# A change to a kernel

A Trainium2 kernel in Tile. Each change is traced through the code before it is run; then its result is given, and at the end why.

## The inputs

From the reference program:

~~~python
D_MODEL = 1024
BATCH = 1
SEQ = 512
DEPTH = 2
N_EVEN = (DEPTH + 1) // 2
N_ODD = DEPTH // 2
MLA_HEADS = 8
MLA_Q_RANK = 384
MLA_KV_RANK = 256
MLA_NOPE = 64
MLA_ROPE = 32
MLA_V = 64
MLA_QK = MLA_NOPE + MLA_ROPE
Q_BLOCK = 128
RET_HEADS = 8
RET_DK = 64
RET_DV = 64
RET_CHUNK = 128
RET_DECAY_BASE = 5.0
GLA_HEADS = 4
GLA_DK = 128
GLA_DV = 256
GLA_GATE_RANK = 16
GLA_TAU = 16.0
GLA_CHUNK = 64
D_FF = 2816
CONV_W = 3
ROPE_THETA = 10000.0
EPS = 1e-6
EVEN_SPLIT = (MLA_Q_RANK, MLA_KV_RANK, MLA_ROPE,
              RET_HEADS * RET_DK, RET_HEADS * RET_DK, RET_HEADS * RET_DV, RET_HEADS * RET_DV)
EVEN_IN = MLA_Q_RANK + MLA_KV_RANK + MLA_ROPE + 2 * RET_HEADS * RET_DK + 2 * RET_HEADS * RET_DV
EVEN_OUT = MLA_HEADS * MLA_V + RET_HEADS * RET_DV
ODD_SPLIT = (GLA_HEADS * GLA_DK, GLA_HEADS * GLA_DK, GLA_HEADS * GLA_DV, GLA_HEADS * GLA_DV,
             GLA_GATE_RANK, GLA_GATE_RANK)
ODD_OUT = GLA_HEADS * GLA_DV
D_MIX = D_MODEL
FOX_HEADS = 8
N_GROUPS = 4
def setup_inputs(seed=0):
    out = dict(first_inputs(seed))
    for name, value in second_inputs(seed + 1).items():
        if name != "x":
            out[name + "_2"] = value
    return out
def setup_inputs(seed=0):
    import zlib
    import numpy as np
    out = dict(_drawn_inputs(seed))
    spreads = {}
    factors = {'mla_q_norm': 8.0,
     'mla_kv_norm': 8.0,
     'mla_q_head_norm': 8.0,
     'mla_k_head_norm': 8.0,
     'ret_out_norm': 13.175,
     'gla_b_gate_fwd': 2.996,
     'gla_b_gate_bwd': 3.142,
     'gla_out_norm': 12.255,
     'ffn_conv_b': 2.75,
     's5_a_re_2': 64.0,
     's5_a_im_2': 31.928,
     's5_log_dt_2': 36.304,
     's5_b_re_2': 45.888,
     's5_b_im_2': 49.872,
     's5_c_re_2': 48.296,
     's5_c_im_2': 51.496,
     's5_b_glu_2': 200.0,
     'mlstm_conv_b_2': 48.455,
     'mlstm_i_bias_2': 64.0,
     'moe_b_group_2': 27.109,
     'moe_b_expert_2': 27.149,
     'ffn_norm': 4.205}
    for name, (base, spread) in spreads.items():
        noise = np.random.default_rng([zlib.crc32(name.encode()), seed]).standard_normal(out[name].shape)
        drawn = base * np.exp(spread * noise) if base else spread * noise
        out[name] = jnp.asarray(drawn.astype(out[name].dtype))
    for name, factor in factors.items():
        out[name] = (out[name] * factor).astype(out[name].dtype)
    return out
~~~

## The kernel

This version passes the check below. Parts that the changes do not touch are left out, as marked.

~~~python
# ... lines 1 to 4 stand in the diff
from concourse import mybir
F32 = mybir.dt.float32
F32R = mybir.dt.float32r
BF16 = mybir.dt.bfloat16
I32 = mybir.dt.int32
ACT = mybir.ActivationFunctionType
ALU = mybir.AluOpType
AX = mybir.AxisListType
PSUM = bass.MemoryType.PSUM
P = 128
S = 512
NH = 12
class Packed:
    def __init__(self, ap):
        self.ap = ap
class Ctx:
    def __init__(self, tc, ctx):
        self.tc, self.nc = tc, tc.nc
        nc = tc.nc
        E = ctx.enter_context
        self.gconst = self.const = E(tc.tile_pool(name="gconst", bufs=1))
        self.res = E(tc.tile_pool(name="res", bufs=8))
        self.rings = [(E(tc.tile_pool(name="wp", bufs=2)), 2, 2)]
        self.nw = 0
        self.nl = 0
        self.nc2 = 0
        self.ident = self.const.tile([P, P], F32, name="ident")
        nc.vector.memset(self.ident, 0.0)
        nc.gpsimd.affine_select(out=self.ident, in_=self.ident, pattern=[[-1, P]], compare_op=ALU.not_equal,
                                fill=1.0, base=0, channel_multiplier=1)
        self.ones = self.const.tile([P, P], F32, name="ones")
        nc.vector.memset(self.ones, 1.0)
        self.ps = E(tc.tile_pool(name="ps", bufs=1, space=PSUM))
        self.epsc = {}
        self.phases = self.spans = None
        self.turns = True
    def pool(self, stack, name, bufs, **kw):
        return stack.enter_context(self.tc.tile_pool(name=name, bufs=bufs, reuse_waits="tile", **kw))
    def start_turns(self, nw, nc2):
        self.nw, self.nc2 = nw, nc2
    def span(self, name, nu=0, keep=False):
        if self.phases and not keep:
            self.phases.close()
            self.phases = None
        if self.spans:
            self.spans.close()
        self.spans = ExitStack()
        del self.rings[1:]
        if nu:
            self.up, self.nu = self.pool(self.spans, name + "u", nu), nu
    def phase(self, name, units=0):
        if self.phases:
            self.phases.close()
        self.phases = ExitStack()
        self.const, self.small = (self.pool(self.phases, name + n, i, side="right") for n, i in (("c", 1), ("s", 2)))
        if units:
            self.up, self.nu = self.pool(self.phases, name + "u", units, side="right"), units
# ... lines 62 to 65 left out
    def u(self, name, shape=None, dt=F32):
        return self.up.tile([P, 512], dt, tag="u", name=name, bufs=self.nu)
    def x(self, name):
        return self.res.tile([P, 512], F32, tag="x", name=name, bufs=8)
    def h(self, name):
        return self.res.tile([P, 512], F32, tag="h", name=name, bufs=4)
# ... lines 72 to 74 left out
        return self.ps.tile([P, 512], F32, tag=tag, name=tag, bufs=2)
# ... lines 76 to 83 left out
    def load(self, src, bufs=1, eng=None):
        if isinstance(src, Packed):
            return src.ap
        self.nl += 1
        t = self.const.tile(list(src.shape), src.dtype, name=f"c{self.nl}")
# ... lines 89 to 96 left out
    def wraw(self, name):
        pool, br, _ = self.rings[-1]
        return pool.tile([P, 2048], F32, tag="wraw", name=name, bufs=br)
# ... lines 100 to 102 left out
        raw = pool.tile([P, 2048], F32, tag="wraw", name="wraw", bufs=br)
        nc.sync.dma_start(raw[:, :n], src)
        hi = pool.tile([P, 2048], F32R, tag="whi", name="whi", bufs=bh)
# ... lines 106 to 113 left out
        return hi, lo
    def mm3(self, out, ahi, alo, bhi, blo, first, last):
        nc = self.nc
        nc.tensor.matmul(out, ahi, bhi, start=first, stop=False)
        nc.tensor.matmul(out, ahi, blo, start=False, stop=False)
        nc.tensor.matmul(out, alo, bhi, start=False, stop=last)
    def mm3_all(self, out, a, b):
        nc, n = self.nc, len(a)
        for k in range(n):
            nc.tensor.matmul(out, a[k][0], b[k][0], start=k == 0, stop=False)
            nc.tensor.matmul(out, a[k][1], b[k][0], start=False, stop=False)
        for k in range(n):
            nc.tensor.matmul(out, a[k][0], b[k][1], start=False, stop=k == n - 1)
    def rsqrt(self, v, n, name="rs"):
        nc = self.nc
        p = v.shape[0]
        ii = self.small.tile([P, 64], I32, tag="rsi", name="rsi")
        r = self.small.tile([P, 64], F32, tag="rsr" + name, name="rsr")
        a = self.small.tile([P, 64], F32, tag="rsa", name="rsa")
        h = self.small.tile([P, 64], F32, tag="rsh", name="rsh")
        ii, r, a, h = ii[:p, :n], r[:p, :n], a[:p, :n], h[:p, :n]
        nc.vector.tensor_scalar(out=ii, in0=v.bitcast(I32), scalar1=1, scalar2=None, op0=ALU.logical_shift_right)
        nc.vector.tensor_scalar(out=r.bitcast(I32), in0=ii, scalar1=-1.0, scalar2=float(0x5F3759DF),
                                op0=ALU.mult, op1=ALU.add)
        nc.vector.tensor_scalar(out=h, in0=v, scalar1=-0.5, scalar2=None, op0=ALU.mult)
        for _ in range(3):
            nc.vector.tensor_tensor(out=a, in0=r, in1=r, op=ALU.mult)
            nc.vector.tensor_tensor(out=a, in0=a, in1=h, op=ALU.mult)
            nc.vector.scalar_tensor_tensor(out=r, in0=a, scalar=1.5, in1=r, op0=ALU.add, op1=ALU.mult)
        return r
    def copy(self, out, in_):
        self.nc2 += 1
        if self.nc2 % 2 or not self.turns:
            self.nc.scalar.activation(out=out, in_=in_, func=ACT.Copy)
        else:
            self.nc.vector.tensor_copy(out=out, in_=in_)
    def rsqrt_wide(self, ps, scale, eps):
        nc = self.nc
        v, r, t = self.u("rwv"), self.u("rwr"), self.u("rwt")
        nc.scalar.activation(out=r, in_=ps, func=ACT.Ln, scale=scale, bias=self.eps(eps))
        nc.vector.tensor_scalar(out=v, in0=ps, scalar1=scale, scalar2=eps, op0=ALU.mult, op1=ALU.add)
        nc.scalar.activation(out=r, in_=r, func=ACT.Exp, scale=-0.5)
        nc.vector.tensor_tensor(out=t, in0=r, in1=r, op=ALU.mult)
        nc.vector.scalar_tensor_tensor(out=t, in0=t, scalar=-0.5, in1=v, op0=ALU.mult, op1=ALU.mult)
        nc.vector.scalar_tensor_tensor(out=r, in0=t, scalar=1.5, in1=r, op0=ALU.add, op1=ALU.mult)
        return r
    def silu2(self, x):
        t = self.u("sl")
        self.nc.scalar.activation(out=t, in_=x, func=ACT.Tanh, scale=0.5)
        self.nc.vector.scalar_tensor_tensor(out=x, in0=t, scalar=1.0, in1=x, op0=ALU.add, op1=ALU.mult)
    def sumsq_add(self, acc, src, first):
        nc = self.nc
        if first:
            nc.scalar.activation(out=acc, in_=src, func=ACT.Square)
        else:
            t = self.u("sq")
            nc.scalar.activation(out=t, in_=src, func=ACT.Square)
# ... lines 171 to 178 stand in the diff
        r, v, a = (self.small.tile([P, 4], F32, tag="rms" + i, name="rms" + i) for i in "rva")
        self.nc.scalar.activation(out=r, in_=ps, func=ACT.Sqrt, scale=1.0 / n, bias=self.eps(eps))
        V.tensor_scalar(out=v, in0=ps, scalar1=-0.5 / n, scalar2=-0.5 * eps, op0=ALU.mult, op1=ALU.add)
        V.reciprocal(out=r, in_=r)
        V.tensor_tensor(out=a, in0=r, in1=r, op=ALU.mult)
        V.tensor_tensor(out=a, in0=a, in1=v, op=ALU.mult)
        V.scalar_tensor_tensor(out=r, in0=a, scalar=1.5, in1=r, op0=ALU.add, op1=ALU.mult)
        return r
    def row_bcast(self, cols, name):
        nc = self.nc
        d = self.u("diag")
        for t in range(4):
            nc.vector.tensor_scalar(out=d[:, t * P:(t + 1) * P], in0=self.ident, scalar1=cols[:, t:t + 1],
                                    scalar2=None, op0=ALU.mult)
        ps = self.tr()
        nc.tensor.matmul(ps, self.ones, d, start=True, stop=True)
        o = self.u(name)
        nc.scalar.activation(out=o, in_=ps, func=ACT.Copy)
        return o
    def split_into(self, hi, lo, src, scale=None, eng=None):
        nc = self.nc
        if scale is None:
            nc.scalar.activation(out=hi, in_=src, func=ACT.Copy)
            (eng or nc.vector).tensor_tensor(out=lo, in0=src, in1=hi.bitcast(F32), op=ALU.subtract)
        else:
            nc.scalar.activation(out=hi, in_=src, func=ACT.Copy, scale=scale)
            nc.vector.scalar_tensor_tensor(out=lo, in0=src, scalar=scale, in1=hi.bitcast(F32), op0=ALU.mult,
                                           op1=ALU.subtract)
def weave(*parts):
    live = [[g, n, 0] for g, n in parts]
    while live:
        p = min(live, key=lambda p: p[2] / p[1])
        p[2] += 1
        try:
            next(p[0])
        except StopIteration:
            live.remove(p)
def chain(*gens):
    for g in gens:
        yield from g
def split_g(K, xT, g):
    xh, xl = [], []
    for k in range(8):
        h, l = K.ur("xh"), K.ur("xl")
        K.split_into(h, l, xT[k], g[:, k:k + 1])
        xh.append(h)
# ... lines 225 to 234 stand in the diff
        K.sumsq_add(acc, xT[k], k == 0)
    xs = split_g(K, xT, g)
    K.sumsq_add(acc, xT[7], False)
    return *xs, K.rms_cols(acc, 1024, 1e-6)
def ffn(K, xT, w_up, conv_w, conv_b, w_down, norm_g, tag, beside=None):
    nc = K.nc
    K.phase(tag)
    g, cb = K.load(norm_g), K.load(conv_b)
    cw = K.load(conv_w).rearrange("p (f c) -> p f c", c=3)
    xh, xl, rc = norm_split(K, xT, g)
    rb = K.row_bcast(rc, "rb")
    eng = nc.vector if beside else None
    beside = beside() if beside else iter(())
    for half in range(2):
        hh, hl = [], []
        for j in range(11):
            f = half * 11 + j
            wh, wl = K.weight(w_up[f], 2048, eng or (nc.gpsimd if f < 2 else None))
            wh = wh.rearrange("p (k c n) -> p k c n", k=8, c=2)
            wl = wl.rearrange("p (k c n) -> p k c n", k=8, c=2)
            pg, pv = K.mm(), K.sc()
            for c, ps in ((0, pg), (1, pv)):
                for k in range(8):
                    K.mm3(ps, wh[:, k, c, :], wl[:, k, c, :], xh[k], xl[k], k == 0, k == 7)
            gt = K.u("gt")
            nc.vector.tensor_tensor(out=gt, in0=pg, in1=rb, op=ALU.mult)
            y = K.u("y")
            nc.scalar.activation(out=y, in_=gt, func=ACT.Identity, scale=cw[:, f, 1:2], bias=cb[:, f:f + 1])
            nc.vector.scalar_tensor_tensor(out=y[:, 1:512], in0=gt[:, 0:511], scalar=cw[:, f, 0:1], in1=y[:, 1:512],
                                           op0=ALU.mult, op1=ALU.add)
            nc.vector.scalar_tensor_tensor(out=y[:, 0:511], in0=gt[:, 1:512], scalar=cw[:, f, 2:3], in1=y[:, 0:511],
                                           op0=ALU.mult, op1=ALU.add)
            nc.scalar.activation(out=y, in_=y, func=ACT.Silu)
            v = K.u("v")
            nc.vector.tensor_tensor(out=v, in0=pv, in1=rb, op=ALU.mult)
            nc.vector.tensor_tensor(out=v, in0=v, in1=y, op=ALU.mult)
            h, l = (K.small.tile([P, 512], F32R, tag="hh", name=n, bufs=NH) if j < NH // 2 else K.ur(n) for n in ("hh", "hl"))
            K.split_into(h, l, v)
            hh.append(h)
            hl.append(l)
            if f > 0:
                next(beside, None)
        for d in range(8):
            wh, wl = K.weight(w_down[half, d], 1408, eng)
            wh = wh[:, :1408].rearrange("p (k n) -> p k n", k=11)
            wl = wl[:, :1408].rearrange("p (k n) -> p k n", k=11)
            ps = (K.mm, K.sc)[d % 2]()
            for k in range(11):
                K.mm3(ps, wh[:, k, :], wl[:, k, :], hh[k], hl[k], k == 0, k == 10)
            nc.vector.tensor_tensor(out=xT[d], in0=xT[d], in1=ps, op=ALU.add)
            next(beside, None)
    for _ in beside:
        pass
def lay_up(w):
    return np.ascontiguousarray(w.reshape(8, P, 2, 22, P).transpose(3, 1, 0, 2, 4)).reshape(22, P, 2048)
def lay_down(w):
# ... lines 291 to 307 left out
    nc.scalar.activation(out=cos, in_=ab, func=ACT.Sin, scale=-1.0, bias=K.eps(float(np.float32(np.pi / 2)))[0:ab.shape[0]])
def rope_tables(K, pos, inv):
    nc = K.nc
    c = K.const
    p = K.load(pos)
    iv = K.load(inv)
    pf = c.tile([P, 4], F32, name="pf")
    nc.vector.tensor_copy(out=pf, in_=p)
    sin, cos = c.tile([P, 4, 48], F32, name="sin"), c.tile([P, 4, 48], F32, name="cos")
    ang, ki = K.u("ang")[:, :192], K.u("ki", dt=I32)[:, :192]
    kf, ab = K.u("kf")[:, :192], K.u("ab")[:, :192]
    for t in range(4):
        nc.vector.tensor_scalar(out=ang[:, t * 48:(t + 1) * 48], in0=iv, scalar1=pf[:, t:t + 1], scalar2=None, op0=ALU.mult)
    sincos(K, sin.rearrange("p a b -> p (a b)"), cos.rearrange("p a b -> p (a b)"), ang, (ki, kf, ab))
    return sin, cos
def proj_T(K, src, n, nk, xh, xl):
    wh, wl = src if isinstance(src, tuple) else K.weight(src, nk * n * P)
    wh = wh[:, :nk * n * P].rearrange("p (k n) -> p k n", k=nk)
    wl = wl[:, :nk * n * P].rearrange("p (k n) -> p k n", k=nk)
    for j in range(n):
        ps = K.mm()
        for k in range(nk):
            K.mm3(ps, wh[:, k, j * P:(j + 1) * P], wl[:, k, j * P:(j + 1) * P], xh[k], xl[k], k == 0, k == nk - 1)
        yield ps
def proj_N(K, src, n, xh, xl):
    nk = len(xh)
    wh, wl = K.weight(src, nk * n)
    wh = wh[:, :nk * n].rearrange("p (k n) -> p k n", k=nk)
    wl = wl[:, :nk * n].rearrange("p (k n) -> p k n", k=nk)
    for t in range(4):
        s = slice(t * P, (t + 1) * P)
        ps = K.mm()[:, :n]
        for k in range(nk):
            K.mm3(ps, xh[k][:, s], xl[k][:, s], wh[:, k, :], wl[:, k, :], k == 0, k == nk - 1)
        yield t, ps
def proj_few(K, src, n, xh, xl):
    wh, wl = (w[:, :8 * n].rearrange("p (k n) -> p k n", k=8) for w in K.weight(src, 8 * n))
    ps = K.mm()[:n]
    for k in range(8):
        K.mm3(ps, wh[:, k, :], wl[:, k, :], xh[k], xl[k], k == 0, k == 7)
    return ps
def bc(ap, n):
    return ap.unsqueeze(2).to_broadcast([ap.shape[0], ap.shape[1], n])
def layer0(K, xT, A, late):
    nc = K.nc
    K.phase("l0")
    c = K.const
    small = K.small
    AD, MU, SU = ALU.add, ALU.mult, ALU.subtract
    V, G = nc.vector, nc.gpsimd
    g = K.load(A["mix_g"])
    ghq, ghk = K.load(A["q_head"]), K.load(A["k_head"])
    go = c.tile([P, 4], F32, name="go")
    V.tensor_scalar(out=go, in0=K.load(A["ret_norm"]), scalar1=0.5, scalar2=None, op0=MU)
    gq, gkv = K.load(A["q_norm"]), K.load(A["kv_norm"])
    w_c0 = K.weight(A["w_c"][0], 1024, V)
# ... lines 364 to 369 stand in the diff
    V.tensor_copy(out=rc, in_=rc0)
    sin, cos = rope_tables(K, A["pos"], A["inv"])
    cqh, cql, ckh, ckl = [], [], [], []
    accq, acck = c.tile([P, 512], F32, name="accq"), c.tile([P, 512], F32, name="acck")
    krT = c.tile([32, 512], F32, name="krT")
    def low_rank():
        for j in range(5):
            ps, = proj_T(K, A["w_c"][j] if j else w_c0, 1, 8, xh, xl)
            h, l = K.ur("ch"), K.ur("cl")
            gg = gq[:, j:j + 1] if j < 3 else gkv[:, j - 3:j - 2]
            K.split_into(h, l, ps, gg)
            K.sumsq_add(accq if j < 3 else acck, ps, j in (0, 3))
            (cqh if j < 3 else ckh).append(h)
            (cql if j < 3 else ckl).append(l)
# ... lines 384 to 390 stand in the diff
        for b in range(2):
            for t, ps in proj_N(K, A[("w_rq", "w_rk")[which]][b], 256, xh, xl):
                tabs = rtab[which][:, t]
                p4 = ps.rearrange("p (h b) -> p h b", b=32)
                xc, xs, xr = (K.u(n)[:, :256] for n in ("xc", "xs", "xr"))
                for o, tab in ((xc, tabs[:, 0]), (xs, tabs[:, 1])):
                    V.tensor_tensor(out=o.rearrange("p (h b) -> p h b", b=32), in0=p4, in1=tab.unsqueeze(1).to_broadcast([P, 8, 32]), op=MU)
                c4, s4, r4 = (o.rearrange("p (h a b) -> p h a b", a=2, b=32) for o in (xc, xs, xr))
                G.tensor_tensor(out=r4[:, :, 0], in0=c4[:, :, 0], in1=s4[:, :, 1], op=SU)
                x = G.tensor_tensor(out=r4[:, :, 1], in0=c4[:, :, 1], in1=s4[:, :, 0], op=AD)
                if t == 1:
                    first.setdefault("rotation", x.ins)
                pt = K.tr()
                for j in range(2):
                    nc.tensor.transpose(pt[:, j * P:(j + 1) * P], xr[:, j * P:(j + 1) * P], K.ident)
                for j in range(2):
                    d = dst[2 * b + j]
                    if which:
                        for i, r in enumerate((slice(0, 64), slice(64, P))):
                            K.copy(d[i][r, t * P:(t + 1) * P], pt[r, j * P:(j + 1) * P])
                    else:
                        K.copy(d[:, t * P:(t + 1) * P], pt[:, j * P:(j + 1) * P])
                yield
    def ret_values():
        for b in range(2):
            for t, ps in proj_N(K, A["w_rv"][b], 256, xh, xl):
                x = nc.scalar.activation(out=rv[t][:, b * 256:(b + 1) * 256], in_=ps, func=ACT.Copy, scale=rc[:, t:t + 1])
                first.setdefault("value", x.ins)
                yield
    def ret_gates():
        for b in range(2):
            for ps in proj_T(K, A["w_rg"][b], 2, 8, xh, xl):
                o = K.u("sg")
                V.tensor_tensor(out=o, in0=ps, in1=rb, op=MU)
                K.silu2(o)
                sg.append(o)
                yield
    rtab = [c.tile([P, 4, 2, 32], F32, name=f"rtab{i}") for i in range(2)]
    for t in range(4):
        for i, tab in enumerate((cos, sin)):
# ... lines 431 to 442 stand in the diff
    nc.scalar.activation(out=y, in_=th, func=ACT.Exp, scale=-float(np.log(2.0)))
    V.tensor_scalar(out=sr, in0=y, scalar1=1.0 / 9, scalar2=1.0 / 8, op0=MU, op1=AD)
    for i in range(7, 0, -1):
        V.tensor_tensor(out=sr, in0=sr, in1=y, op=MU)
        V.tensor_scalar(out=sr, in0=sr, scalar1=1.0 / i, scalar2=None, op0=AD)
    V.tensor_tensor(out=sr, in0=sr, in1=y, op=MU)
    V.tensor_scalar(out=sr, in0=sr, scalar1=-1.0, scalar2=None, op0=MU)
    V.tensor_scalar(out=un, in0=y, scalar1=-1.0, scalar2=1.0, op0=MU, op1=AD)
    V.tensor_scalar(out=un, in0=un, scalar1=1e-19, scalar2=None, op0=ALU.max)
    nc.scalar.activation(out=lg, in_=un, func=ACT.Ln)
    V.tensor_scalar(out=msk, in0=y, scalar1=0.0625, scalar2=None, op0=ALU.is_lt)
    V.copy_predicated(lg, msk, sr)
    it = small.tile([P, 896], I32, tag="D", name="it")
    G.iota(it, pattern=[[1, 896]], base=-384, channel_multiplier=-1)
    dp, dm = c.tile([P, 896], F32, name="dp"), c.tile([P, 896], F32, name="dm")
    G.tensor_scalar(out=dp, in0=it, scalar1=0.0, scalar2=None, op0=ALU.max)
    G.tensor_scalar(out=dm, in0=it, scalar1=-1.0, scalar2=0.0, op0=MU, op1=ALU.max)
    bo = c.tile([P, P], F32, name="bo")
    V.memset(bo, 0.0)
    V.memset(bo[0:64, 0:64], 1.0)
    V.memset(bo[64:128, 64:128], 1.0)
    ones = [None] * 8
    ah, al = list(ones), list(ones)
    sg = []
    def retention():
        for pair in range(4):
            Ds = []
            for h in (2 * pair, 2 * pair + 1):
                D = small.tile([P, 896], F32, tag="D", name="D")
                with K.tc.issue_after(first["rotation"]):
                    G.tensor_scalar(out=D, in0=dp, scalar1=lg[:, h:h + 1], scalar2=None, op0=MU)
                V.scalar_tensor_tensor(out=D, in0=dm, scalar=lg[:, 8 + h:9 + h], in1=D, op0=MU, op1=AD)
                with K.tc.issue_after(first["value"]):
                    nc.scalar.activation(out=D, in_=D, func=ACT.Exp)
                Ds.append(D)
            po = K.sm()
            for k in range(4):
                At = []
                for i in range(2):
                    ps = K.sc()
                    nc.tensor.matmul(ps, rkT[pair][i][:, k * P:(k + 1) * P], rqT[pair], start=True, stop=True)
                    a = K.u("At")
                    V.tensor_tensor(out=a, in0=ps, in1=Ds[i][:, 384 - 128 * k:896 - 128 * k], op=MU)
                    At.append(a)
                yield
                for i in range(2):
                    h = 2 * pair + i
                    nc.tensor.matmul(po[i * 64:(i + 1) * 64, :], rv[k][:, h * 64:(h + 1) * 64], At[i], start=k == 0, stop=k == 3)
            s2 = K.u("s2")
            nc.scalar.activation(out=s2, in_=po, func=ACT.Square)
            yield
            pn = K.mm()
            nc.tensor.matmul(pn, bo, s2, start=True, stop=True)
            r = K.rsqrt_wide(pn, 1.0 / 64, 1e-6)
            o = K.u("ro")
            V.scalar_tensor_tensor(out=o, in0=po, scalar=go[:, pair:pair + 1], in1=sg[pair], op0=MU, op1=MU)
            V.tensor_tensor(out=o, in0=o, in1=r, op=MU)
# ... lines 500 to 506 stand in the diff
        o = c.tile([P, 4], F32, name="s" + nm)
        V.tensor_tensor(out=r2, in0=rc, in1=rc, op=MU)
        V.tensor_tensor(out=v, in0=ps, in1=r2, op=MU)
        V.tensor_scalar(out=v, in0=v, scalar1=1.0 / n, scalar2=1e-6, op0=MU, op1=AD)
        r = K.rsqrt(v, 4, nm)
        V.tensor_tensor(out=o, in0=r, in1=rc, op=MU)
        return o
    sq = second(accq, 384, "q")
    sk = second(acck, 256, "k")
    gqk = c.tile([P, 64], F32, name="gqk")
    V.tensor_tensor(out=gqk, in0=ghq[:, 0:64], in1=ghk[:, 0:64], op=MU)
    qC, qS, kC, kS = (c.tile([P, 4, 2, 16], F32, name=n) for n in ("qC", "qS", "kC", "kS"))
    for C, Sn, gh in ((qC, qS, ghq), (kC, kS, ghk)):
        for t in range(4):
            for o, tab in ((C, cos), (Sn, sin)):
                G.tensor_tensor(out=o[:, t], in0=gh[:, 64:96].rearrange("p (a b) -> p a b", a=2),
                                in1=tab[:, t, 0:16].unsqueeze(1).to_broadcast([P, 2, 16]), op=MU)
    pr = K.sm()
    for t in range(4):
        nc.tensor.transpose(pr[:, t * 32:(t + 1) * 32], krT[:, t * P:(t + 1) * P], K.ident[:32, :32])
    krr = c.tile([P, 4, 2, 16], F32, name="krr")
    k3 = krr.rearrange("p t a b -> p t (a b)")
    V.tensor_tensor(out=k3, in0=pr[:, :128].rearrange("p (t n) -> p t n", n=32), in1=bc(rc, 32), op=MU)
    ssr = c.tile([P, 4], F32, name="ssr")
    tk = small.tile([P, 4, 32], F32, tag="tk", name="tk", bufs=1)
    V.tensor_tensor(out=tk, in0=k3, in1=k3, op=MU)
    V.tensor_reduce(out=ssr, in_=tk, axis=AX.X, op=AD)
    kr = c.tile([P, 4, 2, 16], F32, name="kr")
    ta, tb = small.tile([P, 4, 2, 16], F32, tag="ta", name="ta", bufs=1), small.tile([P, 4, 2, 16], F32, tag="tb", name="tb", bufs=1)
    V.tensor_tensor(out=ta, in0=krr, in1=kC, op=MU)
    V.tensor_tensor(out=tb, in0=krr, in1=kS, op=MU)
    V.tensor_tensor(out=kr[:, :, 0], in0=ta[:, :, 0], in1=tb[:, :, 1], op=SU)
    V.tensor_tensor(out=kr[:, :, 1], in0=ta[:, :, 1], in1=tb[:, :, 0], op=AD)
    sk2, s22 = c.tile([P, 4], F32, name="sk2"), c.tile([P, 4], F32, name="s22")
    V.tensor_tensor(out=sk2, in0=sk, in1=sk, op=MU)
    V.tensor_tensor(out=s22, in0=sq, in1=sq, op=MU)
    qT, kT = [None] * 8, [None] * 8
    vN = [K.h("vN") for _ in range(4)]
    scf, scn = [None] * 2, [None] * 2
    def turn4(x4, dst, t):
        pt = K.tr()
        for h in range(4):
            nc.tensor.transpose(pt[:96, h * P:(h + 1) * P], x4[:, h, :], K.ident)
        for h in range(4):
            K.copy(dst[h][:96, t * P:(t + 1) * P], pt[:96, h * P:(h + 1) * P])
    def heads(b):
        kd, qd = ([K.u(n) for _ in range(4)] for n in ("kT", "qT"))
        for x in kd + qd:
            G.memset(x[96:P], 0.0)
        kT[b * 4:b * 4 + 4], qT[b * 4:b * 4 + 4] = kd, qd
        kn = [K.u("kn")[:, :384].rearrange("p (h d) -> p h d", d=96) for _ in range(4)]
        sn, r2 = c.tile([P, 4, 4], F32, name=f"sn{b}"), c.tile([P, 4, 4], F32, name=f"rk{b}")
        for t, ps in proj_N(K, A["w_ukv"][b], 512, ckh, ckl):
            pk = ps.rearrange("p (h d) -> p h d", d=128)
            s2 = K.u("s2")[:, :256].rearrange("p (h d) -> p h d", d=64)
            nc.scalar.activation(out=s2, in_=pk[:, :, 0:64], func=ACT.Square)
# ... lines 563 to 571 left out
        r = K.rsqrt(nf, 16, "rk").rearrange("p (t h) -> p t h", h=4)
        V.tensor_tensor(out=r2, in0=r, in1=bc(sk, 4), op=MU)
        for t in range(4):
            G.tensor_tensor(out=kn[t][:, :, 64:96], in0=kr[:, t].rearrange("p a b -> p (a b)").unsqueeze(1).to_broadcast([P, 4, 32]),
# ... lines 576 to 580 left out
        for t, ps in proj_N(K, A["w_uq"][b], 384, cqh, cql):
            pq = ps.rearrange("p (h d) -> p h d", d=96)
            s2, qn, xc = K.u("s2"), K.u("qn"), K.u("xc")
            nc.scalar.activation(out=s2[:, :384], in_=ps, func=ACT.Square)
# ... lines 585 to 591 left out
            G.tensor_tensor(out=qv[:, :, 64:80], in0=xc[:, :, 0], in1=xs[:, :, 1], op=SU)
            G.tensor_tensor(out=qv[:, :, 80:96], in0=xc[:, :, 1], in1=xs[:, :, 0], op=AD)
# ... lines 594 to 600 left out
        V.scalar_tensor_tensor(out=scq, in0=r.rearrange("p (t h) -> p t h", h=4), scalar=96.0 ** -0.5, in1=bc(sq, 4), op0=MU, op1=MU)
# ... lines 602 to 605 left out
        ps = K.sc()
# ... lines 607 to 614 left out
    out = lambda half: resid_T(K, xT, A["w_out"][half], ah[half * 4:], al[half * 4:])
    weave((chain(heads(0), heads(1)), 24), (out(1), 8))
    for _ in attention(K, scores, lambda t: 4, vN, ah, al):
        pass
    for _ in out(0):
        pass
def attention(K, scores, blocks, vN, ah, al, result=None):
# ... lines 622 to 630 left out
        K.nc.vector.reciprocal(out=r, in_=r)
        K.nc.vector.tensor_scalar(out=pm[u][:, :n], in0=pm[u][:, :n], scalar1=r, scalar2=None, op0=ALU.mult)
# ... lines 633 to 639 left out
    def values(u):
        pair, t, _ = units[u]
# ... lines 642 to 662 left out
def resid_T(K, xT, w, ah, al):
    for b in range(2):
        for d, ps in enumerate(proj_T(K, w[b], 4, 4, ah, al)):
            K.nc.vector.tensor_tensor(out=xT[b * 4 + d], in0=xT[b * 4 + d], in1=ps, op=ALU.add)
# ... lines 667 to 691 left out
def layer1(K, xT, A):
    nc = K.nc
    K.phase("l1")
    c, small, V, G = K.const, K.small, nc.vector, nc.gpsimd
# ... lines 696 to 717 left out
    xh, xl, rc0 = norm_split(K, xT, g)
    rc = c.tile([P, 4], F32, name="rc")
    V.tensor_copy(out=rc, in_=rc0)
    summed = K.summed
    rb = K.row_bcast(rc, "rb1")
    qk = {}
    def queries_keys(h):
        qk[h] = []
        for i, ps in enumerate(proj_T(K, A["w_gqk"][h], 2, 8, xh, xl)):
# ... lines 727 to 733 left out
        for t, ps in proj_N(K, A["w_gv"][h], 256, xh, xl):
# ... lines 735 to 759 left out
    def gates():
        big = c.tile([P, 8, 512], F32, name="gsum")
        t2 = [K.u("gt2") for _ in range(8)]
# ... lines 763 to 777 left out
    def decays(h, d):
# ... lines 779 to 786 left out
        G.tensor_tensor(out=dl, in0=b8[:, :, last], in1=cm, op=SU)
# ... lines 788 to 793 left out
        G.tensor_copy(out=el2, in_=el)
        G.tensor_tensor(out=p2(el2)[:, :, f], in0=p2(el)[:, :, f], in1=p2(de)[:, :, s], op=MU)
        G.tensor_copy(out=em2, in_=em)
        G.tensor_tensor(out=p2(em2)[:, :, s], in0=p2(em)[:, :, s], in1=p2(de)[:, :, f], op=MU)
        dp = small.tile([P, 4], F32, tag="dp", name="dp")
        G.tensor_tensor(out=dp, in0=p2(de)[:, :, 0], in1=p2(de)[:, :, 1], op=MU)
# ... lines 800 to 809 left out
        G.tensor_tensor(out=qi, in0=w4(t1)[:, :, s], in1=bc(p2(em)[:, :, s], 64), op=MU)
        G.tensor_tensor(out=kd, in0=w4(t3)[:, :, f], in1=bc(p2(el)[:, :, f], 64), op=MU)
        Ss = small.tile([P, 3, 256], F32, tag="Ss", name="Ss", bufs=4)
        for n, p in enumerate([0, 1, 2] if d == 0 else [3, 2, 1]):
# ... lines 814 to 823 left out
    def outputs(h):
# ... lines 825 to 836 left out
        G.tensor_tensor(out=At, in0=At, in1=Ab, op=AD)
# ... lines 838 to 850 left out
        s2, rv = K.u("s2"), small.tile([P, 4], F32, tag="gv", name="gv")
        for p in range(4):
            nc.scalar.activation(out=s2[:, half(p)], in_=pos[p // 2][:, half(p)], func=ACT.Square, accum_out=rv[:, p:p + 1])
        V.tensor_scalar(out=rv, in0=rv, scalar1=1.0 / 256, scalar2=1e-6, op0=MU, op1=AD)
        r = K.rsqrt(rv, 4, "gr")
        V.tensor_tensor(out=r, in0=r, in1=rc, op=MU)
        yield
        ro = [K.u("ro") for _ in range(2)]
# ... lines 859 to 870 left out
    def head(h):
# ... lines 872 to 875 left out
        if h > 0:
            yield from outputs(h - 1)
    def resid(h):
        wh, wl = (x.rearrange("p (k n) -> p k n", k=2) for x in K.weight(A["w_out1"][h], 2048))
        for d in range(8):
# ... lines 881 to 883 left out
            V.tensor_tensor(out=xT[d], in0=xT[d], in1=ps, op=AD)
# ... lines 885 to 888 left out
    first = chain(queries_keys(0), values(0))
    with K.tc.issue_after(summed):
        next(first)
    for _ in first:
        pass
    more = lambda h: chain(queries_keys(h + 1), values(h + 1), silus(h))
    weave((more(0), 8), (head(0), 2))
    weave((more(1), 8), (head(1), 6))
    weave((more(2), 8), (head(2), 6))
    weave((chain(silus(3), resid(0)), 10), (head(3), 6))
    weave((chain(resid(1), resid(2)), 16), (head(4), 4))
    for _ in resid(3):
        pass
# ... lines 902 to 912 left out
def to_N(K, xT, h):
    for b in range(2):
        for t in range(4):
            pt = K.tr()
            for j in range(4):
                K.nc.tensor.transpose(pt[:, j * P:(j + 1) * P], xT[b * 4 + j][:, t * P:(t + 1) * P], K.ident)
# ... lines 919 to 966 left out
def k4(K, name, dt=F32):
    return K.const.tile([P, 1024], dt, tag="k4", name=name, bufs=6)
def s5_params(K, A, D):
    nc = K.nc
    V, G, c, small = nc.vector, nc.gpsimd, K.const, K.small
    AD, MU, SU = ALU.add, ALU.mult, ALU.subtract
    are, aim, ldt = K.load(A["s5_are"]), K.load(A["s5_aim"]), K.load(A["s5_ldt"])
# ... lines 974 to 980 left out
    dt, _ = exp_acc(K, ldt, "dt")
# ... lines 982 to 991 left out
    G.memset(zero, 0.0)
# ... lines 993 to 1013 left out
    cmul(V, zr, zi, (are, aim), (nr, l1[1]), t1, t2, conj=True)
# ... lines 1015 to 1058 left out
    for quad in range(4):
# ... lines 1060 to 1065 left out
        for i, w in enumerate(Ws):
# ... lines 1067 to 1106 left out
def s5_states(K, D, U, S):
# ... lines 1108 to 1117 left out
    R0 = [K.u("R0").rearrange("p (a b) -> p a b", b=64) for _ in range(2)]
# ... lines 1119 to 1156 left out
def s5_outputs(K, D, S, yT):
# ... lines 1158 to 1167 left out
    for b in range(2):
        yT += [K.u("yT") for _ in range(2)]
# ... lines 1170 to 1194 left out
def gelu2(K, x):
    nc, MU, AD = K.nc, ALU.mult, ALU.add
    t = K.u("ge")
    nc.scalar.activation(out=t, in_=x, func=ACT.Square)
# ... lines 1199 to 1204 left out
    K.nc.vector.tensor_scalar(out=x, in0=ps, scalar1=fb, scalar2=None, op0=ALU.add)
# ... lines 1206 to 1218 left out
def out_proj_ln(K, hN, ws, ah, al, o, g, b, route, scale, store):
# ... lines 1220 to 1223 left out
    for t in range(4):
        s = slice(t * P, (t + 1) * P)
        for i, (wh, wl) in enumerate(ws):
# ... lines 1227 to 1253 left out
def affine(K, z, g, b, r, nm, src=None):
# ... lines 1255 to 1260 left out
def load_rows(K, src, tiles=None):
    o = tiles or [K.u("lnr") for _ in range(2)]
    for i, t in enumerate(o):
        K.nc.scalar.dma_start(t, src[i * 512:(i + 1) * 512].unsqueeze(0).to_broadcast([P, 512]))
    return o
def layer2(K, xT, A, D, w_out, gb, hN, expert_pools, route):
    nc = K.nc
    K.phase("x0")
    V, G, c, small = nc.vector, nc.gpsimd, K.const, K.small
# ... lines 1270 to 1274 left out
    G.affine_select(out=cm, in_=cm, pattern=[[-1, P]], compare_op=ALU.is_ge, fill=NEG, base=0, channel_multiplier=1)
# ... lines 1276 to 1278 left out
    for k in range(8):
        h_, l_ = K.ur("xh"), K.ur("xl")
        K.split_into(h_, l_, xT[k])
# ... lines 1282 to 1286 left out
    def inputs():
        for b in range(2):
            for i, ps in enumerate(proj_T(K, A["w_u"][b], 2, 8, xh, xl)):
# ... lines 1290 to 1298 left out
    def queries_keys(b):
        for o, w in ((qT, "w_fq"), (kT, "w_fk")):
            for ps in proj_T(K, A[w][b], 2, 8, xh, xl):
                if o is qT:
                    t = [K.u("fq") for _ in range(2)]
                    for i, r in enumerate((slice(0, 64), slice(64, P))):
                        G.memset(t[i][64 - 64 * i:P - 64 * i], 0.0)
# ... lines 1306 to 1327 left out
    def scores(pair, t, i, den):
        h, n = 2 * pair + i, (t + 1) * P
        if t == 0:
            ps = K.sc()
            for j, x in enumerate((cTh, cTl)):
# ... lines 1333 to 1335 left out
        ps = K.sc()
# ... lines 1337 to 1345 left out
    def glu():
# ... lines 1347 to 1354 left out
        for b in range(2):
            for i, ps in enumerate(proj_T(K, A["w_glu"][b], 2, 4, yh, yl)):
# ... lines 1357 to 1364 left out
    K.turns = False
    outputs = s5_outputs(K, D, st, yT)
    for _ in inputs():
        pass
    weave((chain(forget(), to_N(K, xT, hN), values(), queries_keys(0)), 21), (s5_states(K, D, U, st), 7))
    K.turns = True
# ... lines 1371 to 1376 left out
    weave((attention(K, scores, lambda t: t + 1, vN, ah, al, result), 37),
          (chain(queries_keys(1), outputs, glu(), out_proj(K, hN, w_out[1], ah, al, 4)), 25))
# ... lines 1379 to 1405 left out
    K.span(name, units, keep=True)
    K.ring(name, 2, 3)
def router(K, hN, A, D, tag):
    nc, c, small = K.nc, K.const, K.small
    V, G = nc.vector, nc.gpsimd
# ... lines 1411 to 1420 left out
    G.affine_select(out=trb, in_=onb, pattern=[[1, P]], compare_op=ALU.is_gt, fill=0.0, base=0, channel_multiplier=-1)
# ... lines 1422 to 1425 left out
    ps = K.sm()
    for k in range(8):
        nc.tensor.matmul(ps[:, :20], bcol[:, k:k + 1].to_broadcast([P, P]), w0[:, k], start=k == 0, stop=k == 7)
    for k in range(8):
        nc.tensor.matmul(ps[:, 20:40], K.ones, wr[:, k], start=k == 0, stop=k == 7)
# ... lines 1431 to 1457 left out
    def first_max(x, mx, oh, m):
        wide = lambda a: a.to_broadcast(list(x.shape))
# ... lines 1460 to 1464 left out
    def choose():
# ... lines 1466 to 1475 left out
        for k, o in enumerate((o1, o2)):
# ... lines 1477 to 1479 left out
        ps = K.sm()
# ... lines 1481 to 1516 left out
    return K.up.tile([P, 8, P], BF16, tag="u", name="eq", bufs=K.nu)
def places(K, R, ps, eq):
# ... lines 1519 to 1524 left out
    R["chosen"] = V.tensor_scalar(out=R["idx"], in0=ps[:, 0:16], scalar1=OOB, scalar2=None, op0=ALU.add).ins
# ... lines 1526 to 1536 left out
    K.nc.gpsimd.indirect_dma_start(out=Y, out_offset=None, in_=D["y"], in_offset=bass.IndirectOffsetOnAxis(ap=R["row"][:, i:i + 1], axis=0),
                                   bounds_check=NE * P - 1, oob_is_err=False)
def experts(K, hN, A, D, R, rows, tag):
    nc, tc, small = K.nc, K.tc, K.small
    V, G = nc.vector, nc.gpsimd
    idx, chosen = R["idx"], R["chosen"]
    def load(e, i):
        eng = G if 0 < e < NE - 1 and (i == 2 or e == 1) else V
        return K.weight(A[tag + ("_w_gate", "_w_up", "_w_down")[i]][e], 2048, eng, 4 if e < 4 else 1 if e < NE - 1 else 2, chosen if 0 < e < 3 else None)
    gb = [load_rows(K, r, [K.x("lnr") for _ in range(2)]) for r in rows]
    K.phase(tag, units=14)
    small = K.small
    Xs = [K.const.tile([P, 1024], F32, name=tag + f"X{i}") for i in range(3)]
    def fetch(e):
        X = Xs[e % 3]
        G.indirect_dma_start(out=X, out_offset=None, in_=D["x"], in_offset=bass.IndirectOffsetOnAxis(ap=idx[:, e:e + 1], axis=0),
# ... lines 1553 to 1591 left out
    for x in Xs[:2]:
        G.memset(x, 0.0)
# ... lines 1594 to 1614 left out
    w, pt, ps, sm = K.wraw("mw"), K.tr(), K.mm(), K.sm()
    xT, su = [K.u("mxT") for _ in range(2)], K.u("ms")
    eq = eq_tile(K)
    def more(e):
        X = fetch(e)
        for i in range(2):
            for j in range(4):
                nc.tensor.transpose(pt[:, j * P:(j + 1) * P], X[:, (i * 4 + j) * P:(i * 4 + j + 1) * P], K.ident)
            V.tensor_copy(out=xT[i], in_=pt)
        for i, nm in enumerate(("_w_gate", "_w_up")):
            nc.sync.dma_start(w, A[tag + nm][e])
            wv = w.rearrange("p (k n) -> p k n", k=8)
            for k in range(8):
                nc.tensor.matmul(ps[:, i * 256:(i + 1) * 256], xT[k // 4][:, (k % 4) * P:(k % 4) * P + P], wv[:, k], start=k == 0, stop=k == 7)
# ... lines 1629 to 1663 left out
def combine(K, hN, D, R, Xs, gb):
# ... lines 1665 to 1667 left out
    for _ in range(2):
# ... lines 1669 to 1673 left out
    for t in range(4):
        Y = Ys[2 * t:2 * t + 2]
        w = [R["wr"][:, k * 4 + t:k * 4 + t + 1] for k in range(2)]
        summed = t >= 2
        for k in range(1 + summed):
            nc.scalar.activation(out=Y[k], in_=Y[k], func=ACT.Copy, scale=w[k])
        if summed:
            nc.gpsimd.tensor_tensor(out=Y[0], in0=Y[0], in1=Y[1], op=AD)
        for i in range(2):
            o, cs = hN[t][i], slice(i * 512, i * 512 + 512)
            V.scalar_tensor_tensor(out=o, in0=o, scalar=R["al"], in1=Y[0][:, cs], op0=MU, op1=AD)
            if not summed:
# ... lines 1686 to 1697 left out
def layer3(K, hN, A, w_out, gb, tokens, expert_pools, route):
    nc = K.nc
    V, G = nc.vector, nc.gpsimd
# ... lines 1701 to 1705 left out
    G.memset(v[:, :, :, 128:129], 1.0)
    xh, xl = ([xx[i + k // 4][:, k % 4] for k in range(8)] for i in (0, 2))
    def values(c):
        ws = [[w.rearrange("p (k n) -> p k n", k=8) for w in K.weight(A["w_mv"][2 * c + i], 2048)] for i in range(2)]
        for t in range(4):
            s = slice(t * P, (t + 1) * P)
            for i, (wh, wl) in enumerate(ws):
# ... lines 1713 to 1734 left out
    G.affine_select(out=mk, in_=mk, pattern=[[1, P]], compare_op=ALU.is_ge, fill=-NEG, base=0, channel_multiplier=-1)
# ... lines 1736 to 1738 left out
        ps, ib = proj_few(K, A["w_if"], 40, xh, xl), K.load(A["if_b"])
# ... lines 1740 to 1754 left out
    def queries_keys(h):
        for j, ps in enumerate(proj_T(K, A["w_mqk"][h], 2, 8, xh, xl)):
# ... lines 1757 to 1765 left out
        for ps in proj_T(K, A["w_mo"][c], 2, 8, xh, xl):
# ... lines 1767 to 1771 left out
    def head(h):
        q, k = qk[2 * h], qk[2 * h + 1]
        ps = K.sc()
        for i, x in enumerate((Mh, Ml)):
# ... lines 1776 to 1781 left out
        W = [K.u("W") for _ in range(3)]
# ... lines 1783 to 1827 left out
    for _ in chain(gates(), values(1), queries_keys(0), gate_out(0)):
        pass
    K.turns = False
    weave((heads(), 48), (chain(*[g for h in range(1, 8) for g in ([queries_keys(h)] + ([gate_out(h // 2)] if h % 2 == 0 else []))],
                                out_proj(K, hN, w_out[0], ah, al, 0)), 28))
    K.turns = True
# ... lines 1834 to 1865 left out
def program(tc, A, out):
    nc = tc.nc
    with ExitStack() as ctx:
        K = Ctx(tc, ctx)
        dram = ctx.enter_context(tc.tile_pool(name="dram", bufs=1, space=bass.MemoryType.DRAM))
        D = dict(x=dram.tile([512, 1024], F32, name="dx"), y=dram.tile([NE * P, 1024], F32, name="dy"),
                 er=dram.tile([P, 16, 64], F32, name="der"), ei=dram.tile([P, 16, 64], F32, name="dei"), wt=dram.tile([4, P, 2, 512], F32, name="dwt"),
                 cp=dram.tile([4, P, 2, 512], F32, name="dcp"), t=dram.tile([4, P, 8, P], F32, name="dt"), u=dram.tile([4, P, 512], F32, name="du"))
        A = dict(A)
        unpack(K, A, 0)
        xT = [K.x("xT") for _ in range(8)]
        K.span("a", 42)
        layer0(K, xT, A, lambda: unpack(K, A, 1))
        K.start_turns(1, 0)
        ffn(K, xT, A["f0_up"], A["f0_cw"], A["f0_cb"], A["f0_down"], A["f0_g"], "f0")
        K.start_turns(0, 0)
        layer1(K, xT, A)
        K.start_turns(1, 0)
        K.m8 = K.gconst.tile([P, 16], F32, name="m8")
        ffn(K, xT, A["f1_up"], A["f1_cw"], A["f1_cb"], A["f1_down"], A["f1_g"], "f1", lambda: s5_params(K, A, D))
        hN = [[None, None] for _ in range(4)]
        lns = [(A["ln_g"][i], A["ln_b"][i]) for i in range(4)]
        K.start_turns(0, 1)
        R = layer2(K, xT, A, D, A["x0_out"], lns[0], hN, expert_pools, lambda: router(K, hN, A, D, "m0"))
# ... lines 1890 to 1897 left out
def prep(z):
    z = {n: np.asarray(a) for n, a in z.items()}
    a = dict(xT=np.ascontiguousarray(z["x"][0].T.reshape(8, P, 512).transpose(1, 0, 2)))
# ... lines 1901 to 1905 left out
    for l in range(2):
# ... lines 1907 to 1912 left out
        for n, v in prep_moe(z, l).items():
            a[f"m{l}_{n}"] = v
# ... lines 1915 to 1918 left out
    for i, names in enumerate(PACKS):
        a[f"pk{i}"] = np.concatenate([a.pop(n) for n, _ in names], 1)
    return a
def kernel(**inputs):
    import concourse.bacc as bacc
    from concourse.bass_utils import run_bass_kernel_spmd
# ... lines 1925 to 1934 left out
~~~

## The check

Each version is built for the chip and then run in the instruction-level simulator with its race detector on. The run must end, and the outputs must be finite and agree with the reference within bounds. A version can fail by a data race, a semaphore race, a deadlock, NaN or inf, wrong values, a read of memory that it has not written, or a refusal by the build. The simulator fills memory that was never written with NaN and refuses most reads of bytes that still belong to an earlier tile. Tile gives a tile its slot at its first write; tiles of one tag take their slots in the order in which the code first writes them, while other ready work may be reordered; a deadlock over slots is found when the kernel is built.

## Change 1, to the kernel above

~~~diff
--- before.py
+++ after.py
@@ -1,4 +1,5 @@
 from contextlib import ExitStack
+from itertools import islice
 import numpy as np
 import concourse.bass as bass
 import concourse.tile as tile
@@ -171,8 +172,11 @@
             nc.vector.tensor_tensor(out=acc, in0=acc, in1=t, op=ALU.add)
     def colsum(self, acc):
         ps = self.sm()
+        acc = acc if isinstance(acc, list) else [acc]
         for t in range(4):
-            self.summed = self.nc.tensor.matmul(ps[:, t:t + 1], acc[:, t * P:(t + 1) * P], self.ones[:, 0:1], start=True, stop=True).ins
+            for k, a in enumerate(acc):
+                self.summed = self.nc.tensor.matmul(ps[:, t:t + 1], a[:, t * P:(t + 1) * P], self.ones[:, 0:1], start=k == 0,
+                                                    stop=k == len(acc) - 1).ins
         return ps[:, 0:4]
     def rms_cols(self, acc, n, eps):
         V, ps = self.nc.vector, self.colsum(acc)
@@ -225,10 +229,10 @@
         xl.append(l)
     return xh, xl
 def norm_cols(K, xT):
-    acc = K.u("acc")
+    sq = [K.u("sq") for _ in range(8)]
     for k in range(8):
-        K.sumsq_add(acc, xT[k], k == 0)
-    return K.rms_cols(acc, 1024, 1e-6)
+        K.nc.scalar.activation(out=sq[k], in_=xT[k], func=ACT.Square)
+    return K.rms_cols(sq, 1024, 1e-6)
 def norm_split(K, xT, g):
     acc = K.u("acc")
     for k in range(7):
@@ -364,6 +368,10 @@
     for k in range(8):
         nc.sync.dma_start(xT[k], A["xT"][:, k, :])
     late()
+    rkT = [[K.u("rk") for _ in range(2)] for _ in range(4)]
+    for x, y in rkT:
+        G.memset(x[64:P], 0.0)
+        G.memset(y[0:64], 0.0)
     xh, xl = split_g(K, xT, g)
     rc0 = norm_cols(K, xT)
     rc = c.tile([P, 4], F32, name="rc")
@@ -384,7 +392,7 @@
             yield
         V.tensor_copy(out=krT, in_=proj_few(K, A["w_kr"], 32, xh, xl))
     low = low_rank()
-    for _ in range(2):
+    for _ in range(3):
         next(low)
     first = {}
     def ret_rows(which, dst):
@@ -431,12 +439,7 @@
             V.tensor_scalar(out=rtab[0][:, t, i], in0=tab[:, t, 16:48], scalar1=rc[:, t:t + 1], scalar2=None, op0=MU)
     V.tensor_scalar(out=rtab[1], in0=rtab[0], scalar1=0.125, scalar2=None, op0=MU)
     rqT, rv = ([K.u("rT") for _ in range(4)] for _ in range(2))
-    rkT = [[K.u("rk") for _ in range(2)] for _ in range(4)]
-    for x, y in rkT:
-        G.memset(x[64:P], 0.0)
-        G.memset(y[0:64], 0.0)
-    for _ in chain(ret_rows(0, rqT), ret_rows(1, rkT), ret_values()):
-        pass
+    weave((chain(ret_rows(0, rqT), ret_rows(1, rkT), ret_values()), 24), (islice(low, 2), 3))
     th = K.load(A["theta"])
     y, lg, sr, un = (c.tile([P, 16], F32, name=n) for n in ("thy", "lg", "lgs", "lgu"))
     msk = c.tile([P, 16], I32, name="lgm")
@@ -500,7 +503,7 @@
             ah[4 + pair], al[4 + pair] = K.ur("ah"), K.ur("al")
             K.split_into(ah[4 + pair], al[4 + pair], o)
     rb = K.row_bcast(rc, "rb0")
-    weave((retention(), 20), (chain(ret_gates(), low), 8))
+    weave((retention(), 20), (chain(ret_gates(), low), 5))
     def second(acc, n, nm):
         ps = K.colsum(acc)
         v, r2 = small.tile([P, 4], F32, tag="sv", name="sv"), small.tile([P, 4], F32, tag="sr2", name="sr2")
~~~

### Trace

1. Hunks in order.
 - Import of `islice`.
 - `colsum` takes a tile or a list; with a list, each column `ps[:, t:t + 1]` of one `sm` bank becomes an accumulation of 8 matmuls.
 - `norm_cols` writes eight `sq` tiles in place of one `acc` plus temporaries (pool `up`, tag "u").
 - `layer0` writes the eight `rkT` tiles by GpSimd memset before `split_g`.
 - `low` is stepped three times, not two.
 - The old `rkT` block goes; the rotation/value chain is woven with `islice(low, 2)`.
 - The weight of `chain(ret_gates(), low)` drops from 8 to 5.

2. `colsum`. For t=0, `start=k == 0` and `stop=k == 7` give one flagged start and seven adds into column 0; t=1 starts only after column 0 is complete. Does the start of column 1 spoil column 0? The Trainium skill's PSUM page says such a start clears the written-bits of the bank, not its data, and column 0 receives no further add. The columns are worked one after another, TensorE matmuls run in program order, and the result stays good. `second` still passes a single tile, which becomes a one-element list with start and stop both true. `K.summed` remains the last matmul.

3. `norm_cols`. Eight ScalarE squares, SBUF to SBUF fp32, then 32 matmuls against `self.ones[:, 0:1]`. Operands are legal: contraction 128, output [128,1]. Every `sq[k]` is written in full before it is read. They die after `colsum`.

4. Moved `rkT`. Each pair is [128,512]; `x[64:P]` and `y[0:64]` are zeroed, and `ret_rows(1, rkT)` fills `d[i][r, ...]` with r = 0..63 for i=0 and 64..127 for i=1. Both halves are written before the score matmuls, so the early memset loses nothing. Its cost is eight "u" slots held from this point.

5. `low` steps. One `next` runs j and stops at the `yield`, so three give j=0,1,2 (accq complete, six tiles ch/cl). `islice(low, 2)` runs j=3 and j=4 and stops without asking for a third item, so `krT` is not yet written. The weave by hand: chain step 1 (0/24 against 0/3, the first wins), then j=3; chain steps 2 to 9 (the tie at 8/24 goes to the chain), then j=4 at 1/3; chain to 17; then the islice ends and the rest of the chain follows. `chain` has 8+8+8 = 24 yields. Later `chain(ret_gates(), low)` makes 4 gate yields and a final advance that writes `krT`, before `second` and the `krT` transposes. Dataflow is complete.

6. The slots of `K.u`: `K.span("a", 42)` and `bufs=self.nu`, so tag "u" has 42. The body of `ur` is left out; `K.phase("l0")` opens only a `c` and an `s` pool. A separate set for `ur` would need at least 26 more tiles of 2 KiB (16 xh/xl and 10 ch/cl). Beside 84 KiB for "u", 24 KiB for `x` and `h`, and a ring with two 8 KiB tiles each of `wraw`, `whi` and presumably lo (48 KiB), that comes to about 208 KiB before any constant. The shared tag is therefore the reading that fits the printed lines.

7. Count in the changed code, all alive through a later reader:
 - before the weave: xh, xl 16; `rk` 8; ch/cl 6; total 30. Earlier, 16 + 8 rk + 8 sq = 32, so `norm_cols` fits; the four rope temporaries fit too.
 - after j=3 and j=4 the ch/cl are 10. In `ret_rows(1)`: 16 + 8 + 10 + 4 (`rqT`) = 38, plus xc, xs, xr = 41. Fits; the next trip waits for temporaries that do get freed.
 - in `ret_values` the four `rv` are first written: 38 + 4 = 42. Fits exactly, once the rotation temporaries are gone.

8. Next "u" write in code order: `rb = K.row_bcast(rc, "rb0")`, whose first tile is `d = self.u("diag")`, then `o = self.u(name)`. Tile 43 is asked for. Can any of the 42 be released first?
 - xh/xl: read by all four gate projections and by `proj_few` for `krT`. The gate evacuation is `V.tensor_tensor(out=o, in0=ps, in1=rb, op=MU)`, which needs `rb` and a fresh `sg` slot. The mm tag is limited (`bufs=2` in the printed PSUM return), so the third gate projection cannot even start, and xh keeps its readers.
 - `rk`, `rqT`: read by the scores for k=0..3. Each score is evacuated into `a = K.u("At")`, a "u" tile written after `diag`; two score banks fill and the rest stop. Pair 0 needs eight scores, so rk[0] and rqT[0] stay.
 - `rv`: read by the output matmuls, which need `At`.
 - ch/cl: read by `heads(0)` and `heads(1)` through `proj_N`, which come later and themselves write "u" tiles.
 Tiles of one tag are first written in code order, so `At` and `sg` cannot overtake `diag`. Every holder waits on something behind `diag`, and `diag` waits on a holder. That is a cycle over slots.

9. Cross-check with the removed timing. Formerly only two low steps stood before `row_bcast`: 16 + 4 + 8 + 4 + 4 = 36, with diag and rb 38. At the end of pair 0, rb and two `sg` make 39, and rwr, rwv, rwt bring it to 42 exactly; rk[0] and rqT[0] then free up. The model thus agrees with 42 being just enough before, and the six ch/cl tiles made early are exactly the six slots missing now.

10. Remaining places. The early `late()` ordering is untouched. PSUM tags each hold two banks, and low's `mm` tile is evacuated before its yield, so the weave adds no PSUM cycle. `first["rotation"]` and `first["value"]` are both set before `retention`. No race or unwritten read shows.

11. Weighing: arithmetic, indices and initialisation all close. The slot demand at `row_bcast` is 43 of 42 on every order of the ready work, since each holder's last reader comes behind the blocked tile. The cycle is expected to be found when the kernel is built. The only reservation is the unprinted body of `ur`; the space sum and the match in step 9 both support the shared tag.

Verdict before the run: it deadlocks (chance of passing: 6 in 100).

### Result

The version deadlocked.

~~~text
DeadlockException: Deadlock detected!
Tile D_1539 (needed by I-1540, InstTensorScalarPtr from kernel.py::476) is waiting for a slot of tag 'D' (without tag= or offset=, a tile's tag is its name) of pool 'l0s' (bufs=2); all of that tag's slots are held by D_1400, D_1404.
Tile diag_1391 (needed by I-1392, InstTensorScalarPtr from kernel.py::195) is waiting for a slot of tag 'u' of pool 'au' (bufs=42); all of that tag's slots are held by ch_287, ch_327, ch_369, ch_477, ch_835, cl_288, cl_328, cl_370, cl_478, cl_836, rT_387, rT_388, rT_389, rT_390, rT_391, rT_392, rT_393, rT_394, rk_125, rk_126, rk_127, rk_128, rk_129, rk_130, rk_131, rk_132, xh_141, xh_145, xh_149, xh_153, xh_157, xh_161, xh_165, xh_169, xl_142, xl_146, xl_150, xl_154, xl_158, xl_162, xl_166, xl_170.
Tile sc_1459 (needed by I-1460, InstMatmult from kernel.py::486) is waiting for a slot of tag 'sc' (without tag= or offset=, a tile's tag is its name) of pool 'ps' (bufs=2); all of that tag's slots are held by sc_1409, sc_1413.
Tile whi_1980 (needed by I-1982, InstActivation from kernel.py::112) is waiting for a slot of tag 'whi' (without tag= or offset=, a tile's tag is its name) of pool 'wp' (bufs=2); all of that tag's slots are held by whi_1588, whi_1776.
Tile wraw_2153 (needed by I-2154, InstDMACopy from kernel.py::105) is waiting for a slot of tag 'wraw' (without tag= or offset=, a tile's tag is its name) of pool 'wp' (bufs=2); all of that tag's slots are held by wraw_1978, wraw_2000.
If the tiles on a line above must be live at the same time, raise bufs= for their tag or give some of them another tag.
  line 1934, in kernel: with tile.TileContext(nc, schedule_with_timeline_sim=True) as tc:
~~~

## Trying a fix

Steps 7 and 8 found it: diag_1391 is the 43rd tile of tag 'u' (bufs=42), held by ten ch/cl, eight rT, eight rk and sixteen xh/xl. The D, sc, whi and wraw lines appear to stall downstream. Moving the four rv into the idle tag "h" suffices.

~~~diff
--- before.py
+++ after.py
@@ -439,5 +439,5 @@
             V.tensor_scalar(out=rtab[0][:, t, i], in0=tab[:, t, 16:48], scalar1=rc[:, t:t + 1], scalar2=None, op0=MU)
     V.tensor_scalar(out=rtab[1], in0=rtab[0], scalar1=0.125, scalar2=None, op0=MU)
-    rqT, rv = ([K.u("rT") for _ in range(4)] for _ in range(2))
+    rqT, rv = ([tile("rT") for _ in range(4)] for tile in (K.u, K.h))
     weave((chain(ret_rows(0, rqT), ret_rows(1, rkT), ret_values()), 24), (islice(low, 2), 3))
     th = K.load(A["theta"])
~~~

Before `diag` 38 slots are held, with `rb` 40. After `diag` goes, 39 plus two At and the first sg make 42; its `sl` must wait for the first output matmuls, which need no further "u" tile. After the scores of the fourth retention step rk and rqT begin to go. `vN` takes the four "h" slots only after retention has read rv, and no space is added. Remaining risks: that tight point, and a left-out early use of "h". Chance of passing: 83 in 100.

The patched version passed the check.

The run confirms that moving the four `rv` to tag "h" removes the deadlock; nothing was run on a chip. It is a cure: the demand on "u" falls, and every part of the change stays. Given up is an overlap, as `vN` must wait for the readers of `rv`. The claim that "h" was idle rested partly on left-out lines. The run shows no separate slot counts, so the tight point at `sl` rests on the recount.

## Why change 1 failed

The rule that decides is the stated one: tiles of one tag are first written in code order, so a tile that waits for a slot also holds back each later tile of its tag, and with them the readers that would free the holders. That rule comes from the check's description; the cycle comes from the message and the code. Before the change two `ch`/`cl` pairs came ahead of `rb = K.row_bcast(rc, "rb0")`, and 36 live tiles left six slots free.

On a chip. The build stops while the instructions are being ordered, so no program exists and nothing reaches a chip.

The trace in hindsight. The forecast was right, by the real cause. Steps 7 and 8 decided it, and their count agrees with the message.

One supporting step, step 9, was false; the verdict does not rest on it. Its peak of 42 in the earlier kernel is wrong: `rwr`, `rwv` and `rwt` come after `s2`, which reads `po` after all of pair 0's scores. The two `rk` tiles and the `rqT` tile of pair 0 are therefore free before those three are written, and the count there is 39 - 3 + 3 = 39. Step 9 does not show that 42 was just enough before, and at `diag` the failing version lacks one slot, not six.

Step 6 rested on the left-out body of `ur` and inferred a shared tag from a space sum; the message settles it, with `xh`, `xl`, `ch` and `cl` in tag 'u'. Step 8's stop at two score banks is confirmed by `sc_1459`. No second fault was named, and the patched version showed none.

To carry over. When a change makes tiles of a shared tag live earlier or longer, count those live at each later first write. Where they fill the tag, check that the readers of some holder can all finish without waiting, directly or through other tiles, on that write or on one behind it.
